# A change to a kernel

A Trainium2 kernel in Tile. Each change is traced through the code before it is run; then its result is given, and at the end why.

## The inputs

From the reference program:

~~~python
D_MODEL = 1024
BATCH = 1
SEQ = 2048
DEPTH = 1
N_HEADS_ATTN = 8
HEAD_DIM = 64
ATTN_WIDTH = N_HEADS_ATTN * HEAD_DIM
IDX_HEADS = 8
IDX_DIM = 32
TOPK_MAX = 256
Q_BLOCK = 128
CONV_WIDTH = D_MODEL - ATTN_WIDTH
CONV_GROUPS = 8
CONV_K = 3
MIX_WIDTH = ATTN_WIDTH + CONV_WIDTH
ROPE_THETA = 500000.0
ROPE_DIM = HEAD_DIM // 4
D_FF = ((-(-8 * D_MODEL // 3)) + 255) // 256 * 256
DEEPNORM_ALPHA = (2.0 * DEPTH) ** 0.25
DEEPNORM_BETA = (8.0 * DEPTH) ** -0.25
EPS = 1e-5
NEG_INF = -1e30
IN_SPLITS = (ATTN_WIDTH, HEAD_DIM, HEAD_DIM, IDX_HEADS * IDX_DIM, IDX_DIM, IDX_HEADS,
             CONV_WIDTH, CONV_WIDTH, CONV_WIDTH)
IN_COLS = sum(IN_SPLITS)
kernel_name = "hymba_dsa_shortconv_deepnorm_adaln"
_drawn_inputs = setup_inputs
def setup_inputs(seed: int = 0) -> dict:
    key = jax.random.key(seed)
    ks = jax.random.split(key, 17)
    n = jax.random.normal
    f32 = jnp.float32
    L = DEPTH
    return {
        "x": n(ks[0], (BATCH, SEQ, D_MODEL), f32),
        "c": n(ks[1], (BATCH, D_MODEL), f32),
        "w_ada": n(ks[2], (L, D_MODEL, 6 * D_MODEL), f32) * (D_MODEL ** -0.5),
        "b_ada": n(ks[3], (L, 6 * D_MODEL), f32) * 0.02,
        "w_in": n(ks[4], (L, D_MODEL, IN_COLS), f32) * (D_MODEL ** -0.5),
        "conv_w": n(ks[5], (L, CONV_K, CONV_WIDTH), f32) * (CONV_K ** -0.5),
        "attn_norm_g": 1.0 + 0.1 * n(ks[6], (L, ATTN_WIDTH), f32),
        "conv_norm_g": 1.0 + 0.1 * n(ks[7], (L, CONV_WIDTH), f32),
        "w_out": n(ks[8], (L, MIX_WIDTH, D_MODEL), f32) * (MIX_WIDTH ** -0.5) * DEEPNORM_BETA,
        "ln1_g": 1.0 + 0.1 * n(ks[9], (L, D_MODEL), f32),
        "ln1_b": 0.02 * n(ks[10], (L, D_MODEL), f32),
        "w_gate": n(ks[11], (L, D_MODEL, D_FF), f32) * (D_MODEL ** -0.5),
        "w_up": n(ks[12], (L, D_MODEL, D_FF), f32) * (D_MODEL ** -0.5),
        "w_down": n(ks[13], (L, D_FF, D_MODEL), f32) * (D_FF ** -0.5) * DEEPNORM_BETA,
        "ln2_g": 1.0 + 0.1 * n(ks[14], (L, D_MODEL), f32),
        "ln2_b": 0.02 * n(ks[15], (L, D_MODEL), f32),
    }
def setup_inputs(seed=0):
    import zlib
    import numpy as np
    out = dict(_drawn_inputs(seed))
    spreads = {}
    factors = {'conv_norm_g': 2.842, 'ln1_b': 2.831, 'ln2_b': 2.878, 'attn_norm_g': 2.959}
    for name, (base, spread) in spreads.items():
        noise = np.random.default_rng([zlib.crc32(name.encode()), seed]).standard_normal(out[name].shape)
        drawn = base * np.exp(spread * noise) if base else spread * noise
        out[name] = __import__('jax').numpy.asarray(drawn.astype(out[name].dtype))
    for name, factor in factors.items():
        out[name] = (out[name] * factor).astype(out[name].dtype)
    return out
~~~

## The kernel

This version passes the check below. Parts that the changes do not touch are left out, as marked.

~~~python
import math
from contextlib import ExitStack
from statistics import NormalDist
import numpy as np
import concourse.bass as bass
import concourse.tile as tile
from concourse import mybir
from concourse._compat import with_exitstack
F32 = mybir.dt.float32
F16 = mybir.dt.float16
BF16 = mybir.dt.bfloat16
I32 = mybir.dt.int32
# ... lines 13 to 15 left out
PSUM = bass.MemoryType.PSUM
DRAM = bass.MemoryType.DRAM
P = 128
D = 1024
S = 2048
NB = S // P
KT = D // P
NCH = 4
CH = 512
H = 8
DH = 64
# ... lines 27 to 30 left out
NF = DFF // P
NP = NF // 2
HM = (1, 2, 6, 5, 7, 3, 4)
# ... lines 34 to 37 left out
WS = 64.0
SS2 = 2.0 ** 80
WI_SCALE = float(np.float32(IH ** -0.5 * ID ** -0.5)) * SS2
# ... lines 41 to 46 stand in the diff
BG0 = 0
# ... lines 48 to 54 stand in the diff
def MDMA(nc): return nc.gpsimd.dma_start
LASTG = [(10, 1)]
VP = []
def GDMA(nc): return nc.sync.dma_start
MB = 4
PB = 5
# ... lines 61 to 81 left out
C_ID = 0
C_BLK = 128
C_MASK = 256
# ... lines 85 to 90 left out
C_IOTA = C_EXP + NB
C_DELTA = C_IOTA + 8
C_END = C_DELTA + 8
def constants():
# ... lines 95 to 97 left out
    t[:, C_BLK:C_BLK + P] = (p[:, None] // DH == p[None, :] // DH) / DH
    t[:, C_MASK:C_MASK + P] = np.where(p[None, :] > p[:, None], NEG, 0.0)
    inv = (500000.0 ** (-(np.arange(0, 16, 2) / 16))).astype(np.float32)
    ang = (np.arange(S, dtype=np.float32)[:, None] * inv[None, :]).astype(np.float64)
# ... lines 102 to 110 left out
            t[r, C_Z + b] = z
            t[r, C_SL + b] = 1.0 / (n * nd.pdf(z))
            t[r, C_N + b] = n
# ... lines 114 to 120 stand in the diff
def ties():
    return np.broadcast_to(-(np.arange(S) + 1).astype(np.float16), (P, S)).copy()
def rsqrt(V, pool, dst, src, eps):
    n = dst.shape[1]
# ... lines 125 to 128 left out
    V.tensor_scalar(v, src, eps, None, op0=ALU.add)
    V.tensor_scalar(i, v.bitcast(I32), 1, None, op0=ALU.logical_shift_right)
# ... lines 131 to 133 left out
        V.tensor_tensor(a, y, y, op=ALU.mult)
        V.tensor_tensor(a, a, v, op=ALU.mult)
        V.scalar_tensor_tensor(dst if k == 2 else y, a, 1.5, y, op0=ALU.add, op1=ALU.mult)
@with_exitstack
def body(ctx: ExitStack, tc: tile.TileContext, A, out, dbg=None, force=False):
    nc = tc.nc
    V, S_, G, T = nc.vector, nc.scalar, nc.gpsimd, nc.tensor
    dma = nc.sync.dma_start
    dbg = dbg or {}
    def dram(name, shape, dt):
        pool = ctx.enter_context(tc.tile_pool(name="d_" + name, bufs=1, space=DRAM))
        return pool.tile(shape, dt, name=name)
    qi_d = [dram(f"qi_d{b}", [P, IH * P], F16) for b in range(NB)]
    q_d = [dram(f"q_d{b}", [P, H * P], F16) for b in range(NB)]
# ... lines 148 to 150 left out
    xn_d = [dram(f"xn_d{b}", [P, D], F32) for b in range(NB)]
    h2_d = [dram(f"h2_d{b}", [P, KT * P], F32) for b in range(NB)]
    t_d = {m: dram(f"t_d{m}", [P, 2, 4, CH], F16) for m in HM[3:]}
    g_d2 = [{m: dram(f"gg_d{g}_{m}", [P, 4, NP, 2, P], F16) for m in HM} for g in range(2)]
    cp = ctx.enter_context(tc.tile_pool(name="cp", bufs=1))
    attn = ctx.enter_context(ExitStack())
    kp = attn.enter_context(tc.tile_pool(name="kp", bufs=1))
    ct = kp.tile([P, C_END], F32, name="ct")
    ident = ct[:, C_ID:C_ID + P]
    ident16 = cp.tile([P, P], F16, name="ident16")
    ones = cp.tile([P, P], F32, name="ones")
    G.memset(ones, 1.0)
    epst = cp.tile([P, 1], F32, name="epst")
    G.memset(epst, EPS)
    pp = cp.tile([P, 92], F32, name="pp")
    dma(pp, A["perpart"])
# ... lines 167 to 170 left out
    g_d = [dram(f"g_d{i}", [P, D], F32) for i in range(2)]
    k1T = kp.tile([P, S], F16, name="k1T")
    k2T = kp.tile([72, S], F16, name="k2T")
# ... lines 174 to 181 stand in the diff
    def tbank():
        return psf.tile([P, 1024], F16, tag="b", name="tb", bufs=4)
    p1 = ExitStack()
    wp = p1.enter_context(tc.tile_pool(name="wp", bufs=1))
    start = ExitStack()
    rp0 = start.enter_context(tc.tile_pool(name="rp0", bufs=1, side="right"))
    def raw(n, name):
        return rp0.tile([P, n], F32, tag="raw", name=name, bufs=RAW0)
    def split_w(dst_hi, dst_lo, w):
        S_.activation(dst_hi, w, AF.Copy, scale=WS)
        V.scalar_tensor_tensor(dst_lo, w, WS, dst_hi, op0=ALU.mult, op1=ALU.subtract)
    w1h = wp.tile([P, KT, G1N], F16, name="w1h")
    w1l = wp.tile([P, KT, G1N], F16, name="w1l")
    def load_w1(ks):
        for k in ks:
            r = raw(G1N, f"w1r{k}")
            dma(r, A["w1"][k * P:(k + 1) * P, 0:G1N])
# ... lines 199 to 202 left out
    V.tensor_scalar(th, th, 1.0, None, op0=ALU.add)
    V.reciprocal(th, th)
    V.tensor_tensor(ca, th, cc, op=ALU.mult)
    def ada_acc(j, hh):
        acc = rp0.tile([P, CH], F32, tag="ada", name=f"ada{j}{hh}", bufs=2)
        for kt in range(KT):
            w = raw(CH, f"wa{j}{hh}_{kt}")
            dma(w, A["w_ada"][kt * P:(kt + 1) * P, j * D + hh * CH:j * D + (hh + 1) * CH])
            if kt == 0:
                V.tensor_scalar(acc, w, ca[:, 0:1], 0.0, op0=ALU.mult, op1=ALU.add)
            else:
                V.scalar_tensor_tensor(acc, w, ca[:, kt:kt + 1], acc, op0=ALU.mult, op1=ALU.add)
# ... lines 215 to 219 left out
    def ada_rest():
        for j in (3, 4, 2, 5):
            for hh in range(2):
                cs = slice(j * D + hh * CH, j * D + (hh + 1) * CH)
                acc = vp.tile([P, CH], F32, tag="ada", name=f"ada{j}{hh}", bufs=1)
                for kt in range(KT):
                    w = vp.tile([P, CH], F32, tag="cr", name="wa", bufs=3)
                    dma(w, A["w_ada"][kt * P:(kt + 1) * P, cs])
                    if kt == 0:
                        G.tensor_scalar(acc, w, ca[:, 0:1], 0.0, op0=ALU.mult, op1=ALU.add)
                    else:
                        G.tensor_scalar(w, w, ca[:, kt:kt + 1], 0.0, op0=ALU.mult, op1=ALU.add)
                        G.tensor_tensor(acc, acc, w, op=ALU.add)
                    if kt % 2:
# ... lines 234 to 238 left out
                else:
                    bb = vp.tile([P, CH], F32, tag="cr", name=f"adab{j}{hh}", bufs=3)
                    dma(bb, A["b_ada"][0:1, cs].broadcast_to([P, CH]))
                    T.matmul(ps, ones, acc, start=True, stop=True)
                    V.tensor_tensor(bb, ps, bb, op=ALU.add)
                    dma(g_d[j == 5][:, hh * CH:(hh + 1) * CH], bb)
# ... lines 245 to 250 left out
    def new_h(c):
        return [hp.tile([P, KT, CH], F16, name=f"{x}{c}") for x in ("hi", "lo")]
    def make_h(c):
        hi, lo = new_h(c)
        for k in range(KT):
            r = wp.tile([P, CH], F32, tag="xr", name=f"xr{c}_{k}", bufs=XR)
            dma(r, A["xT"][k * P:(k + 1) * P, c * CH:(c + 1) * CH])
            modulate(r, k)
# ... lines 259 to 264 stand in the diff
        load_w1(ks)
        for j, dst in ((0, sh1[hh]), (1, sc1[hh])):
            pa = psf.tile([P, 1024], F32, tag="x", name="pa", bufs=2)
            ada_col(pa, ada_acc(j, hh), j, hh * 4, 4, dst, float(j))
        for k in ks:
            r = raw(CH, f"xr0_{k}")
            dma(r, A["xT"][k * P:(k + 1) * P, 0:CH])
            modulate(r, k)
            hi, lo = hts[0]
            S_.activation(hi[:, k], r, AF.Copy)
            (V if k % 2 else G).tensor_tensor(lo[:, k], r, hi[:, k], op=ALU.subtract)
# ... lines 276 to 281 stand in the diff
            for a, b in ((hi, wh), (hi, wl), (lo, wh)):
                T.matmul(ps, a[:, k, tsl], b[:, k, wsl], start=n == 0, stop=n == 3 * KT - 1)
                n += 1
    start.close()
    tks = ExitStack()
    tk = tks.enter_context(tc.tile_pool(name="tk", bufs=1, side="right", reuse_waits="tile"))
    tb_ = front.enter_context(tc.tile_pool(name="tb_", bufs=1, side="right", reuse_waits="tile"))
    tie = tb_.tile([P, S], F16, name="tie")
    dma(tie, A["ties"])
    kiT = tb_.tile([P, S], F16, name="kiT")
    wis = tb_.tile([P, NB, IH], F32, name="wis")
    def rope(E, pool, t16, nh, b):
        cosb = ct[:, C_ROPE_C + b * 16:C_ROPE_C + (b + 1) * 16].unsqueeze(1).broadcast_to([P, nh, 16])
        sinb = ct[:, C_ROPE_S + b * 16:C_ROPE_S + (b + 1) * 16].unsqueeze(1).broadcast_to([P, nh, 16])
# ... lines 296 to 299 left out
        E.tensor_tensor(t16[:, :, 0:8], ra[:, :, 0:8], rb[:, :, 8:16], op=ALU.subtract)
        E.tensor_tensor(t16[:, :, 8:16], ra[:, :, 8:16], rb[:, :, 0:8], op=ALU.add)
    def proj1(b):
        hi, lo = hts[b // 4]
        tsl = slice((b % 4) * P, (b % 4 + 1) * P)
        bsl = slice(b * P, (b + 1) * P)
        ps = bank()
        project(ps[:, 0:G1N], hi, lo, tsl, w1h, w1l, slice(0, G1N))
        t1 = wp.tile([P, G1N], F32, tag="t1", name=f"t1_{b}", bufs=2)
        S_.activation(t1, ps[:, 0:G1N], AF.Copy, scale=1.0 / WS)
        R = t1[:, 0:320].rearrange("p (h d) -> p h d", d=32)
        rope(getattr(nc, ROPE1), wp, R[:, :, 0:16], 10, b)
# ... lines 312 to 314 left out
        kb = R[:, 8:9].broadcast_to([P, 2, ID])
        V.tensor_copy(kd[:, :, 0], kb)
        V.tensor_tensor(kd[:, :, 1], kb, kd[:, :, 0], op=ALU.subtract)
        kk = t1[:, 288:352]
        k1 = ks[:, 128:256].rearrange("p (u d) -> p u d", u=2)
        V.tensor_copy(k1, kk.unsqueeze(1).broadcast_to([P, 2, DH]))
        V.tensor_tensor(ks[:, 256:320], kk, ks[:, 128:192], op=ALU.subtract)
        G.memset(ks[:, 320:328], 1.0)
# ... lines 323 to 325 left out
        for _ in range(SKEW):
# ... lines 327 to 351 left out
        ps = bank()
# ... lines 353 to 366 left out
        ps = psf.tile([P, 1024], F32, tag="x", name="xs", bufs=2)
# ... lines 368 to 391 left out
    def topk(blocks, scs):
# ... lines 393 to 411 left out
        tcur, lo, hi = sm("tc", 2), sm("lo", 2), sm("hi", 2)
# ... lines 413 to 417 left out
        V.tensor_tensor(a, sd, cst(C_Z), op=ALU.mult)
        V.tensor_tensor(t, a, mu, op=ALU.add)
# ... lines 420 to 494 left out
    early = len(GROUPS)
# ... lines 496 to 569 left out
        for _ in range(n):
# ... lines 571 to 579 left out
        live = []
# ... lines 581 to 593 left out
    wqp = p4.enter_context(tc.tile_pool(name="wqp", bufs=1, side="right", reuse_waits="tile"))
# ... lines 595 to 608 left out
    wca = p2.enter_context(tc.tile_pool(name="wca", bufs=1, reuse_waits="tile"))
# ... lines 610 to 618 left out
    qp = p3.enter_context(tc.tile_pool(name="qp", reuse_waits="tile", bufs=1))
    wcs = []
    for i in run_jobs([projq(b, *hts[b // 4]) for b in range(NB)], QPULL):
        if i == 4:
            wcs.append(load_wc(0, wca, lambda: qp.tile([P, CH], F32, tag="qr", name="qr", bufs=3)))
    p3.close()
    p4.close()
    vp = p2.enter_context(tc.tile_pool(name="vp", reuse_waits="tile", bufs=1))
# ... lines 627 to 630 left out
    def conv(c, t, hi, lo, wh, wl):
        pss = []
        for j in (1, 2, 0):
# ... lines 634 to 643 left out
            if j == 2:
                u = cv("u", F32, CH + 2)
                G.tensor_copy(u[:, 0:2], halo[:, t])
                V.scalar_tensor_tensor(u[:, 2:], ps, 1.0 / WS, g, op0=ALU.mult, op1=ALU.mult)
                G.tensor_copy(halo[:, t], u[:, CH:])
# ... lines 649 to 657 left out
        T.matmul(pv, ct[:, C_BLK:C_BLK + P], g, start=True, stop=True)
        S_.activation(g, pv, AF.Ln, bias=epst)
        S_.activation(g, g, AF.Exp, scale=-0.5)
        G.tensor_tensor(y, y, g, op=ALU.mult)
# ... lines 662 to 664 left out
        G.tensor_tensor(m[:, :, 1], y4, m[:, :, 0], op=ALU.subtract)
# ... lines 666 to 668 left out
    for t in range(4):
        for c in range(NCH):
            if c == 1 and t < 3:
                wcs.append(load_wc(t + 1, wca if t % 2 else vp, lambda: vp.tile([P, CH], F32, tag="cr", name="cr", bufs=3)))
            g = conv(c, t, *hts[c], *wcs[t])
            for j in range(3):
                next(g)
                if j == 0 and prev is not None:
                    for _ in prev:
                        pass
                pull(YPULL)
                next(ada, None)
            prev = g
    for _ in prev:
        pass
    for _ in ada:
        pass
# ... lines 686 to 707 stand in the diff
                    wol = ap.tile([P, KT, D], F16, name="wol")
                G.tensor_scalar(r, r, nrmg[:, k:k + 1], 0.0, op0=ALU.mult, op1=ALU.add)
                G.tensor_tensor(r, r, g1b, op=ALU.mult)
                split_w(woh[:, k], wol[:, k], r)
            V.tensor_tensor(sa, ln1g, sc2e, op=ALU.mult)
            V.tensor_tensor(sb, ln1b, sc2e, op=ALU.mult)
            V.tensor_tensor(sb, sb, sh2e, op=ALU.add)
# ... lines 715 to 725 stand in the diff
                if b:
                    G.memset(u[:, 0:P], 0.0)
                G.tensor_copy(u[:, b * P:n_all], u01)
            return qst, q2, u
        def maxima(b, qst, q2, u):
            n_all = (b + 1) * P
            nck = (n_all + 511) // 512
            mp = ap.tile([P, H, 4], F32, tag="mp", name=f"mp{b}", bufs=2)
            for h in range(H):
                for j in range(nck):
                    w = min(512, n_all - j * 512)
                    ps = mbank()
                    T.matmul(ps[:, 0:w], qst[:, h], k1T[:, j * 512:j * 512 + w], start=True, stop=True)
# ... lines 739 to 743 left out
            G.memset(mx[:, 0:64], 0.0)
            if nck > 1:
                V.tensor_reduce(mx[:, 64:72], mp[:, :, 0:nck], axis=AX.X, op=ALU.max)
            else:
# ... lines 748 to 756 stand in the diff
            parts = []
            for g in range(2):
                hs = slice(g * 4, g * 4 + 4)
                pl_ = psa.tile([P, CH], F32, tag="l", name="l", bufs=LB)
# ... lines 761 to 772 stand in the diff
            for h in range(H):
                g, hh = h // 4, h % 4
                ph, pr = parts[g]
                o = po[:, g, hh * 65:hh * 65 + 65]
                lhs = ph[:, hh * P:(hh + 1) * P]
                T.matmul(o, lhs, vst[:, kt, 64:129], start=kt == 0 and hh == 0, stop=False)
# ... lines 779 to 788 stand in the diff
            V.tensor_tensor(ms[:, 1], o3[:, :, 64], o3[:, :, 64], op=ALU.mult)
# ... lines 790 to 796 stand in the diff
            yield
# ... lines 798 to 805 stand in the diff
            yield
            z = ap.tile([P, D], F32, tag="z", name=f"z{b}", bufs=1)
            st = ap.tile([P, 2, 6], F32, tag="st", name=f"st{b}", bufs=2)
            for hh in range(2):
# ... lines 810 to 812 left out
                for k in (4, 5, 6, 7, 0, 1, 2, 3):
                    hi = ah[:, k] if k < 4 else mc[:, k - 4, 0]
                    lo = al[:, k] if k < 4 else mc[:, k - 4, 1]
                    for a, w in ((hi, woh), (hi, wol), (lo, woh)):
# ... lines 817 to 826 left out
            V.tensor_scalar(z, z, mv[:, 0:1], rs, op0=ALU.subtract, op1=ALU.mult)
            dma(xn_d[b], z)
# ... lines 829 to 831 left out
            for hh in range(2):
                ps = mbank()
                for k in range(4):
                    T.transpose(ps[:, k * P:(k + 1) * P], z[:, (hh * 4 + k) * P:(hh * 4 + k + 1) * P], ident)
                for k in range(4):
                    kk = hh * 4 + k
                    S_.activation(h2[:, kk], ps[:, k * P:(k + 1) * P], AF.Identity, scale=sa[:, kk:kk + 1],
                                  bias=sb[:, kk:kk + 1])
                yield
# ... lines 841 to 846 stand in the diff
                    next(job[0])
                    n -= 1
                    job[1] -= 1
                except StopIteration:
                    job[0] = None
        steps = [(p, b, kt) for p, b in enumerate(ORDER) for kt in range(b + 1)]
        held, peaks, tiles_, outs_, mixes = {}, {}, {}, {}, []
        def peak(p):
            if p < NB:
                b = ORDER[p]
                while background is not None and any(b in g for g in LATE) and b not in settled:
                    next(background)
# ... lines 859 to 912 stand in the diff
        for _ in range(FILL[0]):
            next(fill, None)
        advance(mixes[0], TAIL)
        for _ in range(FILL[1]):
            next(fill, None)
        advance(mixes[0], 999)
        for _ in fill:
            pass
# ... lines 921 to 939 stand in the diff
    temps = Ring("t", [P, CH], F32)
    prods = Ring("th", [P, CH], F32)
    outs = Ring("st", [P, 4, 2, P], F16)
    def left(E, a, y, m):
        if m == 6:
            E.tensor_tensor(a[0], a[0], a[2], op=ALU.subtract)
            E.tensor_tensor(y, a[3], a[0], op=ALU.subtract)
            return y
        if m == 5:
            E.tensor_tensor(a[2], a[2], a[3], op=ALU.add)
        if m == 3:
            E.tensor_tensor(a[1], a[1], y, op=ALU.subtract)
        return a[{1: 0, 7: 0, 2: 1, 3: 1, 5: 2, 4: 3}[m]]
    def right(E, b, y, m):
        if m == 7:
            E.tensor_tensor(y, b[3], b[1], op=ALU.subtract)
            return y
        if m == 5:
            E.tensor_tensor(b[1], b[1], b[0], op=ALU.subtract)
        if m == 6:
            E.tensor_tensor(b[0], y, b[0], op=ALU.add)
        if m == 4:
            E.tensor_tensor(b[2], b[2], b[0], op=ALU.subtract)
        return b[{1: 0, 6: 0, 5: 1, 2: 2, 4: 2, 3: 3}[m]]
    RIGHT = (1, 7, 5, 6, 2, 4, 3)
    MATS = ("wg", "wu")
    def raw_w(mat, p, r, hh):
# ... lines 967 to 1000 stand in the diff
            yield
    HT = [{}, {}]
    def prep_h(grp):
        for i in range(4):
            b = []
            for k in range(2):
                for t in range(2):
                    x = raws(f"hr{grp}{i}{t}{k}")
                    dma(x, h2_d[grp * 8 + t * 4 + i][:, k * CH:(k + 1) * CH])
                    b.append(x)
            y = sums(f"yh{grp}{i}")
            for m in RIGHT:
                x = right(G, b, y, m)
                kept = HT[grp].get(m)
                if kept is None:
                    o = outs(f"ht{grp}{i}_{m}").rearrange("p a x t -> p (a x t)").rearrange("p (x n) -> p x n", x=2)
                    hi, lo = o[:, 0], o[:, 1]
                else:
                    hi, lo = (kept[:, z, i].rearrange("p k t -> p (k t)") for z in range(2))
                S_.activation(hi, x, AF.Copy)
                V.tensor_tensor(lo, x, hi, op=ALU.subtract)
                if kept is None:
                    dma(t_d[m][:, :, i], o)
                yield
    def held_h(pool, grp, ms):
        for m in ms:
            HT[grp][m] = pool.tile([P, 2, 4, 4, P], F16, name=f"h{grp}_{m}")
    fe = [None]
    early_h = [None]
    W0 = {}
    def after_late():
# ... lines 1032 to 1038 stand in the diff
            for _ in late[0]:
                pass
            tks.close()
            fe[0] = ff.enter_context(tc.tile_pool(name="fe", bufs=1, side="right", reuse_waits="tile"))
            for r, n in ((wring, 8), (raws, 6), (sums, 2), (temps, 2), (prods, 1), (outs, 2)):
                r.add(fe[0], n)
            early_h[0] = ff.enter_context(ExitStack())
            pool = early_h[0].enter_context(tc.tile_pool(name="feh", bufs=1, side="right", reuse_waits="tile"))
            held_h(pool, 0, HM[:3])
# ... lines 1048 to 1053 left out
    def gated(dst, y, x):
        if x == 0:
            S_.activation(dst, y, AF.Tanh, scale=0.5 / WS)
# ... lines 1057 to 1075 stand in the diff
        x4 = x.rearrange("p (a t) -> p a t", t=P)
# ... lines 1077 to 1097 stand in the diff
                    V.tensor_tensor(u[x], ps, u[x], op=ALU.add)
                else:
                    y = v[x] if m == 3 else u[x]
                    V.tensor_tensor(y, ps, y, op=ALU.add)
                gated(gm, y, x)
                yield
            if m == 7:
                g[3] = gm
                put_g(p, grp, 4, gm)
            if m == 3:
                g[2] = gm
                y2 = sums(f"yg{grp}{p}")
                for q in (6, 7, 5):
                    put_g(p, grp, q, left(V if (p, grp) in LASTG else G, g, y2, q))
            if m == 4:
                g[1] = gm
                for q in (2, 3):
# ... lines 1115 to 1129 stand in the diff
        V.tensor_reduce(fl, fx, axis=AX.X, op=ALU.add)
        pf = bank_()
        T.matmul(pf[0:1, 0:1], fl, ones[:, 0:1], start=True, stop=True)
        V.tensor_scalar(fi, pf[0:1, 0:1], 1.0 if force else 0.0, 1.0, op0=ALU.add, op1=ALU.min)
        yield from head(bank_)
    tc_ = tks.enter_context(tc.tile_pool(name="tc_", bufs=1, side="right", reuse_waits="tile"))
    late[0] = late_topk(tc_)
    ahead = after_late()
    attention(ahead, at_block, unsettled)
# ... lines 1139 to 1145 stand in the diff
            for _ in head(lambda: ps2.tile([P, CH], F32, tag="f", name="f", bufs=4)):
                pass
    attn.close()
    psb = ctx.enter_context(tc.tile_pool(name="psb", reuse_waits="tile", bufs=1, space=PSUM))
# ... lines 1150 to 1165 stand in the diff
    def wd_slots(R):
        for n in range(24):
            yield R.tile([P, 2, CH], F16, name=f"wdr{n}")
        for n in range(8):
            yield wring(f"wdw{n}")
        for n in range(2):
            yield outs(f"wdt{n}").rearrange("p a x t -> p (a x t)").rearrange("p (x n) -> p x n", x=2)
        n = 0
        while True:
            yield fo[0].tile([P, 2, CH], F16, name=f"wdo{n}")
            n += 1
    def prep_wd():
        R = ff.enter_context(tc.tile_pool(name="fw", bufs=1, side="right", reuse_waits="tile"))
        gpool[0] = R
        slots = wd_slots(R)
        for p in range(NP):
            b = []
            for r in range(2):
                for hh in range(2):
                    x = raws(f"wd{p}_{r}{hh}")
                    dma(x, A["wd"][2 * p + r][:, hh * CH:(hh + 1) * CH])
                    b.append(x)
            y = sums(f"yd{p}")
            for m in RIGHT:
                x = right(V if p in VP else G, b, y, m)
                w = next(slots)
# ... lines 1192 to 1195 left out
    fo = [None]
    gpool = [None]
    pwd = prep_wd()
# ... lines 1199 to 1218 stand in the diff
                    pass
            if p == NP - 1 and grp == 0:
# ... lines 1221 to 1232 stand in the diff
                                 ("l2b", A["ln2_b"], None), ("g2b", g_d[1], None)):
            rows[name] = []
            for hh in range(2):
                t_ = prods("l1g0") if (name, hh) == ("l1g", 0) else fo[0].tile([P, CH], F32, name=f"{name}{hh}")
                dma(t_, src[0:1, hh * CH:(hh + 1) * CH].broadcast_to([P, CH]))
                if scale is not None:
                    V.tensor_scalar(t_, t_, scale, None, op0=ALU.mult)
                rows[name].append(t_)
    def second_norm(b, z, st):
# ... lines 1242 to 1247 left out
        for hh in range(2):
# ... lines 1249 to 1251 left out
            (V if b == NB - 1 else G).tensor_tensor(z[hh], z[hh], rows["l2b"][hh], op=ALU.add)
            dma(out[b * P:(b + 1) * P, ns], z[hh])
    PIECES = ((0, 4), (4, 8), (8, 11))
    def down(q, m, ps, p0, p1_):
        g = gpool[0].tile([P, 4, 2, P], F16, tag="gi", name=f"gi{q}_{m}{p0}", bufs=4)[:, 0:p1_ - p0]
        dma(g, g_d2[q // 4][m][:, q % 4, p0:p1_])
        for p in range(p0, p1_):
            while (HM[-1], p) not in wd_tiles or (HM[-2], p) not in wd_tiles:
                next(pwd)
            for n, (x, y) in enumerate(((0, 0), (0, 1), (1, 0))):
                T.matmul(ps, g[:, p - p0, x], wd_tiles[m, p][:, y], start=p == 0 and n == 0,
                         stop=p == NP - 1 and n == 2)
    for q in range(8):
        blocks = (q // 4 * 8 + q % 4, q // 4 * 8 + q % 4 + 4)
        banks = {}
        if q == 0:
            banks = {m: fbank() for m in HM}
            for piece in PIECES:
                for m in HM:
                    down(q, m, banks[m], *piece)
            load_rows()
        z = [raws(f"z{q}{k}") for k in range(4)]
        u = temps(f"du{q}")
        sts = [fo[0].tile([P, 2, 6], F32, tag="st6", name=f"fst{b}", bufs=3) for b in blocks]
        for m in HM:
# ... lines 1277 to 1289 left out
            if k is not None:
                b, hh = blocks[k // 2], k % 2
                E = V if (q, m) == (7, 4) else G
# ... lines 1293 to 1301 left out
def general_topk(tc, A, s_d, u_d):
    nc = tc.nc
    V, G, dma = nc.vector, nc.gpsimd, nc.sync.dma_start
    with tc.tile_pool(name="gp", bufs=2) as gp:
# ... lines 1306 to 1371 left out
~~~

## The check

Each version is built for the chip and then run in the instruction-level simulator with its race detector on. The run must end, and the outputs must be finite and agree with the reference within bounds. A version can fail by a data race, a semaphore race, a deadlock, NaN or inf, wrong values, a read of memory that it has not written, or a refusal by the build. The simulator fills memory that was never written with NaN and refuses most reads of bytes that still belong to an earlier tile. Tile gives a tile its slot at its first write; tiles of one tag take their slots in the order in which the code first writes them, while other ready work may be reordered; a deadlock over slots is found when the kernel is built.

## Change 1, to the kernel above

~~~diff
--- before.py
+++ after.py
@@ -41,6 +41,13 @@
 TGT = 252.0
 NITER = 9
 SKEW = 1
+I4S = False
+DVB = ()
+DVK = 0
+PW = PV = PF = PM = None
+BGP = None
+MXP = 400
+QN = 8
 GROUPS = [(2, 3, 4, 5), (6, 7, 8), (9, 10)]
 LATE = [(11, 12, 13), (14, 15)]
 BG = 1
@@ -48,7 +55,7 @@
 TAIL = 10
 HEAD = 2
 FILL = [2, 1]
-ORDER = [2, 4, 7, 0, 10, 1, 9, 3, 8, 5, 6, 11, 12, 13, 14, 15]
+ORDER = [2, 4, 7, 0, 10, 1, 9, 3, 8, 5, 6, 11, 13, 12, 15, 14]
 KEEP = 3
 LAG = 2
 LB = 2
@@ -114,7 +121,7 @@
     t[:, C_EXP:C_EXP + NB] = (np.arange(NB) + 1) * P - TOPK
     t[:, C_IOTA:C_IOTA + 8] = np.arange(1, 9)
     for r in range(8):
-        t[64 + r, C_DELTA + r] = 1.0
+        t[64 + r, C_DELTA + r] = -1.0
     return t
 def bits():
     return np.broadcast_to((1 << np.arange(30, -1, -1)).astype(np.int32), (P, 31)).copy()
@@ -174,8 +181,8 @@
     vst = kp.tile([P, NB, 129], F16, name="vst")
     flag = kp.tile([P, NB], F32, name="flag")
     front = ExitStack()
-    hp = front.enter_context(tc.tile_pool(name="hp", bufs=1))
-    psf = front.enter_context(tc.tile_pool(name="psf", bufs=1, space=PSUM))
+    hp = front.enter_context(tc.tile_pool(reuse_waits="tile", name="hp", bufs=1))
+    psf = front.enter_context(tc.tile_pool(reuse_waits="tile", name="psf", bufs=1, space=PSUM))
     ca = cp.tile([P, KT], F32, name="ca")
     def bank():
         return psf.tile([P, CH], F32, tag="b", name="b", bufs=4)
@@ -259,6 +266,9 @@
             S_.activation(hi[:, k], r, AF.Copy)
             G.tensor_tensor(lo[:, k], r, hi[:, k], op=ALU.subtract)
         return hi, lo
+    i1 = kp.tile([P, P], BF16, name="i1")
+    i4 = i1.unsqueeze(1).broadcast_to([P, 4, P])
+    u01 = kp.tile([P, P], BF16, name="u01")
     hts = [new_h(0)]
     for hh in range(2):
         ks = range(hh * 4, hh * 4 + 4)
@@ -276,6 +286,8 @@
         if hh == 0:
             dma(ct, A["const"])
             V.tensor_copy(ident16, ident)
+            G.tensor_copy(i1, ident)
+            G.tensor_copy(u01, ct[:, C_MASK:C_MASK + P])
     def project(ps, hi, lo, tsl, wh, wl, wsl):
         n = 0
         for k in range(KT):
@@ -686,22 +698,41 @@
     pull(100000)
     p2.close()
     front.close()
-    def attention(background=None, at_block=None, at_end=None):
-        at = ExitStack()
+    class Ring:
+        def __init__(self, tag, shape, dt):
+            self.tag, self.shape, self.dt, self.slots, self.i = tag, shape, dt, [], 0
+        def add(self, pool, n):
+            self.i = len(self.slots)
+            self.slots += [(pool, n)] * n
+        def drop(self, pool):
+            self.slots = [x for x in self.slots if x[0] is not pool]
+            self.i = 0
+        def __call__(self, name):
+            pool, n = self.slots[self.i % len(self.slots)]
+            self.i += 1
+            return pool.tile(self.shape, self.dt, tag=self.tag, name=name, bufs=n)
+    def attention(background=None, at_block=None, at_end=None, slim=False):
+        keep, lag, pb_, look, two, three = (1, 0, 1, 0, 1, 1) if slim else (KEEP, LAG, PB, 2, 2, 3)
+        at, aw = ExitStack(), ExitStack()
         ap = at.enter_context(tc.tile_pool(name="ap", reuse_waits="tile", bufs=1))
+        aq = [None]
+        qsts, q2s, uas = Ring("qst", [P, H, P], F16), Ring("q2", [72, H, P], F16), Ring("ua", [P, S], BF16)
+        for r in (qsts, q2s, uas):
+            r.add(ap, 1)
+        def open_aq():
+            aq[0] = aw.enter_context(tc.tile_pool(name="aq", reuse_waits="tile", bufs=1))
+            if look:
+                for r in (qsts, q2s, uas):
+                    r.add(aq[0], look)
         psa = at.enter_context(tc.tile_pool(name="psa", reuse_waits="tile", bufs=1, space=PSUM))
         psm = at.enter_context(tc.tile_pool(name="psm", reuse_waits="tile", bufs=1, space=PSUM))
         def mbank():
             return psm.tile([P, CH], F32, tag="m", name="m", bufs=MB)
-        i4 = ap.tile([P, 4, P], BF16, name="i4")
-        V.tensor_copy(i4, ident.unsqueeze(1).broadcast_to([P, 4, P]))
-        u01 = ap.tile([P, P], BF16, name="u01")
-        V.tensor_copy(u01, ct[:, C_MASK:C_MASK + P])
         def out_weights():
             g1b = ap.tile([P, D], F32, tag="z", name="g1b", bufs=1)
             dma(g1b, g_d[0])
             for k in range(KT):
-                r = ap.tile([P, D], F32, tag="x", name="wr", bufs=KEEP)
+                r = ap.tile([P, D], F32, tag="x", name="wr", bufs=keep)
                 dma(r, A["w_out"][k * P:(k + 1) * P])
                 if k == 0:
                     woh = ap.tile([P, KT, D], F16, name="woh")
@@ -715,11 +746,11 @@
             return woh, wol
         def loads(b):
             n_all = (b + 1) * P
-            qst = ap.tile([P, H, P], F16, tag="qst", name=f"qst{b}", bufs=3)
+            qst = qsts(f"qst{b}")
             dma(qst.rearrange("p h t -> p (h t)"), q_d[b])
-            q2 = ap.tile([72, H, P], F16, tag="q2", name=f"q2_{b}", bufs=3)
+            q2 = q2s(f"q2_{b}")
             dma(q2[0:64].rearrange("p h t -> p (h t)"), q_d[b][0:64])
-            u = ap.tile([P, S], BF16, tag="ua", name=f"ua{b}", bufs=3)
+            u = uas(f"ua{b}")
             if b >= 2:
                 dma(u[:, 0:n_all], u_d[b - 2])
             else:
@@ -748,9 +779,9 @@
                 V.tensor_copy(mx[:, 64:72], mp[:, :, 0])
             pm = mbank()
             T.transpose(pm[0:72, 0:P], mx, ident)
-            for h in range(H):
-                V.tensor_scalar(q2[64:72, h], pm[64:72, 0:P], ct[64:72, C_DELTA + h:C_DELTA + h + 1], -1.0,
-                                op0=ALU.mult, op1=ALU.mult)
+            for h in range(0, H, QN):
+                V.tensor_tensor(q2[64:72, h:h + QN], pm[64:72, 0:P].unsqueeze(1).broadcast_to([8, QN, P]),
+                                ct[64:72, C_DELTA + h:C_DELTA + h + QN].unsqueeze(2).broadcast_to([8, QN, P]), op=ALU.mult)
             yield
         def weigh(b, kt, qst, q2, u):
             ksl = slice(kt * P, (kt + 1) * P)
@@ -761,12 +792,12 @@
                 T.matmul(pl_, k1T[:, ksl], qst[:, hs], start=True, stop=False)
                 T.matmul(pl_, u[:, ksl], i4, start=False, stop=False)
                 T.matmul(pl_, k2T[:, ksl], q2[:, hs], start=False, stop=True)
-                p32 = ap.tile([P, CH], F32, tag="p32", name="p32", bufs=PB)
-                ph = ap.tile([P, CH], F16, tag="ph", name="ph", bufs=2 * LAG + 2)
-                pr = ap.tile([P, CH], F16, tag="pr", name="pr", bufs=2 * LAG + 2)
+                p32 = aq[0].tile([P, CH], F32, tag="p32", name="p32", bufs=pb_)
+                ph = aq[0].tile([P, CH], F16, tag="ph", name="ph", bufs=2 * lag + 2)
+                pr = aq[0].tile([P, CH], F16, tag="pr", name="pr", bufs=2 * lag + 2)
                 S_.activation(p32, pl_, AF.Exp, scale=DH ** -0.5)
                 S_.activation(ph, p32, AF.Copy)
-                G.tensor_tensor(pr, p32, ph, op=ALU.subtract)
+                (V if g and b in DVB and kt >= DVK else G).tensor_tensor(pr, p32, ph, op=ALU.subtract)
                 parts.append((ph, pr))
             return parts
         def values(b, kt, po, *parts):
@@ -779,10 +810,10 @@
                 T.matmul(o[:, 0:64], lhs, vst[:, kt, 0:64], start=False, stop=False)
                 T.matmul(o, pr[:, hh * P:(hh + 1) * P], vst[:, kt, 64:129], start=False, stop=kt == b and hh == 3)
         def finish(b, po):
-            ov = ap.tile([P, 2, 4, 65], F32, tag="ov", name=f"ov{b}", bufs=2)
+            ov = aq[0].tile([P, 2, 4, 65], F32, tag="ov", name=f"ov{b}", bufs=two)
             S_.activation(ov, po[:, :, 0:260].rearrange("p g (h d) -> p g h d", d=65), AF.Copy)
             o3 = ov.rearrange("p g h d -> p (g h) d")
-            sq = ap.tile([P, H, DH], F32, tag="asq", name=f"asq{b}", bufs=1)
+            sq = aq[0].tile([P, H, DH], F32, tag="asq", name=f"asq{b}", bufs=1)
             V.tensor_tensor(sq, o3[:, :, 0:64], o3[:, :, 0:64], op=ALU.mult)
             ms = ap.tile([P, 2, H], F32, tag="ms", name=f"ms{b}", bufs=2)
             V.tensor_reduce(ms[:, 0], sq, axis=AX.X, op=ALU.add)
@@ -790,7 +821,7 @@
             V.scalar_tensor_tensor(ms[:, 0], ms[:, 1], EPS * DH, ms[:, 0], op0=ALU.mult, op1=ALU.add)
             V.tensor_scalar(ms[:, 1], ms[:, 0], 1.0 / DH, None, op0=ALU.mult)
             rsqrt(V, ap, ms[:, 0], ms[:, 1], 0.0)
-            on = ap.tile([P, H, DH], F32, tag="on", name=f"on{b}", bufs=3)
+            on = ap.tile([P, H, DH], F32, tag="on", name=f"on{b}", bufs=three)
             V.tensor_tensor(on, o3[:, :, 0:64], ms[:, 0].unsqueeze(2).broadcast_to([P, H, DH]), op=ALU.mult)
             return on
         def mix(b, on, x, mc):
@@ -798,8 +829,8 @@
             pt = mbank()
             for k in range(4):
                 T.transpose(pt[:, k * P:(k + 1) * P], on[:, 2 * k:2 * k + 2].rearrange("p h d -> p (h d)"), ident)
-            ah = ap.tile([P, 4, P], F16, tag="ah", name=f"ah{b}", bufs=2)
-            al = ap.tile([P, 4, P], F16, tag="al", name=f"al{b}", bufs=2)
+            ah = ap.tile([P, 4, P], F16, tag="ah", name=f"ah{b}", bufs=two)
+            al = ap.tile([P, 4, P], F16, tag="al", name=f"al{b}", bufs=two)
             p4 = pt.rearrange("p (k t) -> p k t", t=P)
             S_.activation(ah, p4, AF.Copy)
             V.tensor_tensor(al, p4, ah, op=ALU.subtract)
@@ -841,6 +872,14 @@
             dma(h2_d[b], h2.rearrange("p k t -> p (k t)"))
             yield
         MIXN = 15
+        def at_(x):
+            return ExitStack() if x is None else tc.high_priority(offset=x)
+        def urgent(job, n):
+            if MXP is None:
+                advance(job, n)
+            else:
+                with tc.high_priority(offset=MXP):
+                    advance(job, n)
         def advance(job, n):
             while n > 0 and job[0] is not None:
                 try:
@@ -859,54 +898,67 @@
                 held[p] = loads(b)
                 peaks[p] = [maxima(b, *held[p]), H * ((b + 4) // 4) + 1]
         peak(0)
-        advance(peaks[0], 999)
-        peak(1)
+        urgent(peaks[0], 999)
         sa = ap.tile([P, KT], F32, name="sa")
         sb = ap.tile([P, KT], F32, name="sb")
         woh, wol = out_weights()
-        for i in range(len(steps) + LAG):
+        open_aq()
+        if look:
+            peak(1)
+        for i in range(len(steps) + lag):
             if i < len(steps):
                 p, b, kt = steps[i]
                 left = b - kt
                 if kt == 0:
-                    while mixes and mixes[0][2] <= p - KEEP:
+                    while mixes and mixes[0][2] <= p - keep:
                         advance(mixes.pop(0), 999)
-                    peak(p + 2)
-                    advance(peaks.pop(p), 999)
+                    if look or p:
+                        peak(p + look)
+                    urgent(peaks.pop(p), 999)
                     if at_block is not None:
                         at_block(p)
-                    mc = ap.tile([P, 4, 2, P], F16, tag="mc", name=f"mc{b}", bufs=KEEP)
+                    mc = ap.tile([P, 4, 2, P], F16, tag="mc", name=f"mc{b}", bufs=keep)
                     dma(mc, m_d[b // 4][:, b % 4])
-                    x = ap.tile([P, D], F32, tag="x", name=f"x{b}", bufs=KEEP)
+                    x = ap.tile([P, D], F32, tag="x", name=f"x{b}", bufs=keep)
                     dma(x, A["x"][b * P:(b + 1) * P])
                     outs_[p] = x, mc
-                tiles_[i] = weigh(b, kt, *held[p])
-            if i >= LAG:
-                pp_, pb, pk = steps[i - LAG]
+                with at_(PW):
+                    tiles_[i] = weigh(b, kt, *held[p])
+            if i >= lag:
+                pp_, pb, pk = steps[i - lag]
                 if pk == 0:
                     po = psa.tile([P, 2, CH], F32, tag="o", name=f"o{pb}", bufs=1)
-                values(pb, pk, po, *tiles_.pop(i - LAG))
+                with at_(PV):
+                    values(pb, pk, po, *tiles_.pop(i - lag))
                 if pk == pb:
                     held.pop(pp_)
-                    mixes.append([mix(pb, finish(pb, po), *outs_.pop(pp_)), MIXN, pp_])
+                    with at_(PF):
+                        on_ = finish(pb, po)
+                    mixes.append([mix(pb, on_, *outs_.pop(pp_)), MIXN, pp_])
             if i < len(steps):
                 if background is not None and i >= BG0:
                     for _ in range(BG):
-                        next(background, None)
+                        if BGP is None:
+                            next(background, None)
+                        else:
+                            with tc.high_priority(offset=BGP):
+                                next(background, None)
                 near, far = peaks.get(p + 1), peaks.get(p + 2)
                 if near is not None:
                     n = -(-near[1] // max(left - EARLY, 1))
                     if far is not None:
                         n = max(n, -(-(near[1] + far[1]) // max(left + ORDER[p + 1] - EARLY, 1)))
                     k = min(n, near[1]) if near[0] is not None else 0
-                    advance(near, k)
+                    urgent(near, k)
                     if far is not None and n > k:
-                        advance(far, n - k)
+                        urgent(far, n - k)
                 for _ in range(MIXR[min(len(mixes), 3)]):
                     if mixes:
-                        advance(mixes[0], 1)
+                        with at_(PM):
+                            advance(mixes[0], 1)
                         if mixes[0][0] is None:
                             mixes.pop(0)
+        aw.close()
         fill = at_end(mbank) if at_end is not None else iter(())
         while len(mixes) > 1:
             advance(mixes.pop(0), 999)
@@ -921,19 +973,6 @@
         at.close()
     late = [None]
     ff = ctx.enter_context(ExitStack())
-    class Ring:
-        def __init__(self, tag, shape, dt):
-            self.tag, self.shape, self.dt, self.slots, self.i = tag, shape, dt, [], 0
-        def add(self, pool, n):
-            self.i = len(self.slots)
-            self.slots += [(pool, n)] * n
-        def drop(self, pool):
-            self.slots = [x for x in self.slots if x[0] is not pool]
-            self.i = 0
-        def __call__(self, name):
-            pool, n = self.slots[self.i % len(self.slots)]
-            self.i += 1
-            return pool.tile(self.shape, self.dt, tag=self.tag, name=name, bufs=n)
     wring = Ring("w", [P, 2, CH], F16)
     raws = Ring("fr", [P, CH], F32)
     sums = Ring("ws", [P, CH], F32)
@@ -967,34 +1006,24 @@
         t = raws(f"{mat}{p}_{r}{hh}")
         dma(t, A[mat][2 * p + r][:, hh * CH:(hh + 1) * CH])
         return t
-    def prep_w(p, W, ops, early=True):
-        R = {}
+    BLOCKS = ((0, 0), (0, 1), (1, 0), (1, 1))
+    def prep_w(p, W, ops=HM, first=BLOCKS, then={}):
+        R, Y = {}, {}
         def load(r, hh):
             for mat in MATS:
                 R[mat, r, hh] = raw_w(mat, p, r, hh)
-        if early is None:
-            load(0, 1)
-            load(0, 0)
-            load(1, 0)
-        elif early is True:
-            for r, hh in ((0, 0), (0, 1), (1, 0), (1, 1)):
-                load(r, hh)
-        else:
-            for m, r, hh in ((5, 0, 0), (7, 1, 0), (3, 1, 1), (4, 0, 1)):
-                early(m)
-                load(r, hh)
+        for rh in first:
+            load(*rh)
         yield
-        Y = {}
         for m in HM:
-            if m == 6 and early is None:
-                load(1, 1)
+            if m in then:
+                load(*then[m])
             for mat in MATS:
-                if m == 6:
+                if m == 6 and len(ops) > 1:
                     Y[mat] = sums(f"y{mat}{p}")
-                if m not in ops and m != 6:
+                elif m not in ops:
                     continue
-                a = [R.get((mat, r, hh)) for r in range(2) for hh in range(2)]
-                x = left(G, a, Y.get(mat), m)
+                x = left(G, [R.get((mat, *rh)) for rh in BLOCKS], Y.get(mat), m)
                 if m in ops:
                     W[mat, m] = w = wring(f"w{mat}{p}_{m}")
                     split_w(w[:, 0], w[:, 1], x)
@@ -1032,7 +1061,7 @@
         yield from late[0]
         while fe[0] is None:
             yield
-        yield from prep_w(0, W0, (1, 2, 6, 5), early=None)
+        yield from prep_w(0, W0, (1, 2, 6, 5), ((0, 1), (0, 0), (1, 0)), {6: (1, 1)})
         yield from prep_h(0)
     def at_block(p):
         if p == NB - 3:
@@ -1057,19 +1086,22 @@
             V.scalar_tensor_tensor(dst, dst, 1.0, y, op0=ALU.add, op1=ALU.mult)
         else:
             V.scalar_tensor_tensor(dst, dst, 0.5 / WS / WS, y, op0=ALU.mult, op1=ALU.mult)
-    def hidden1(bank_, W, h, u, g11, space):
-        for m in HM[:3]:
+    def hidden1(bank_, W, h, u, v, g11, space):
+        for m in HM[:4]:
             for x, mat in enumerate(MATS):
                 ps = bank_()
                 multiply(ps, W[mat, m], h[m])
                 if m == 1:
                     S_.activation(u[x], ps, AF.Copy)
                 elif m == 2:
-                    c = space(x)
+                    c = space("c", x)
                     V.tensor_tensor(c, ps, u[x], op=ALU.add)
                     gated(g11, c, x)
+                elif m == 6:
+                    V.tensor_tensor(u[x], ps, u[x], op=ALU.add)
                 else:
-                    V.tensor_tensor(u[x], ps, u[x], op=ALU.add)
+                    v[x] = space("v", x)
+                    V.tensor_tensor(v[x], ps, u[x], op=ALU.add)
                 yield
     def put_g(p, grp, m, x):
         o = outs(f"go{grp}{p}_{m}")
@@ -1077,21 +1109,14 @@
         S_.activation(o[:, :, 0], x4, AF.Copy)
         (V if (p, grp) in LASTG else G).tensor_tensor(o[:, :, 1], x4, o[:, :, 0], op=ALU.subtract)
         GDMA(nc)(g_d2[grp][m][:, :, p], o)
-    def hidden2(bank_, W, h, u, g11, p, grp):
-        v = {}
+    def hidden2(bank_, W, h, u, v, g11, p, grp):
         g = [g11, None, None, None]
         put_g(p, grp, 1, g11)
-        for m in HM[3:]:
-            if m != 5:
-                gm = prods(f"g{grp}{p}_{m}")
+        for m in HM[4:]:
+            gm = prods(f"g{grp}{p}_{m}")
             for x, mat in enumerate(MATS):
                 ps = bank_()
                 multiply(ps, W[mat, m], h[m])
-                if m == 5:
-                    v[x] = temps(f"v{grp}{p}_{x}")
-                    V.tensor_tensor(v[x], ps, u[x], op=ALU.add)
-                    yield
-                    continue
                 if m == 7:
                     y = temps(f"c{grp}{p}_{x}")
                     V.tensor_tensor(y, ps, v[x], op=ALU.add)
@@ -1115,15 +1140,26 @@
                     put_g(p, grp, q, left(V if (p, grp) in LASTG else G, g, y2, q))
     heads = {}
     def head(bank_):
-        if "u" not in heads:
-            heads["u"] = [temps(f"u{x}") for x in range(2)]
-            heads["g"] = prods("g11")
-            heads["x"] = sums("x11")
-        yield from hidden1(bank_, W0, HT[0], heads["u"], heads["g"], lambda x: heads["x"])
+        yield from hidden1(bank_, W0, HT[0], heads["u"], heads["v"], heads["g"],
+                           lambda k, x: heads["x"] if k == "c" else heads["v"][x])
     fi = cp.tile([1, 1], I32, name="fi")
+    few_s = ff.enter_context(ExitStack())
     def unsettled(bank_):
         for _ in ahead:
             pass
+        heads["u"] = [temps(f"u{x}") for x in range(2)]
+        heads["g"] = prods("g11")
+        heads["x"] = sums("x11")
+        held_h(early_h[0].enter_context(tc.tile_pool(name="fel", bufs=1, side="right", reuse_waits="tile")), 0, HM[3:])
+        few = few_s.enter_context(tc.tile_pool(name="few", bufs=1, side="right", reuse_waits="tile"))
+        heads["v"] = [few.tile([P, CH], F32, name=f"v{x}") for x in range(2)]
+        wring.add(few, 4)
+        for m in HM[3:]:
+            dma(HT[0][m].rearrange("p x a k t -> p (x a k t)"), t_d[m].rearrange("p x a n -> p (x a n)"))
+        for _ in prep_w(0, W0, (7, 3), ((0, 0), (1, 0), (1, 1)), {3: (0, 1)}):
+            pass
+        return flags(bank_)
+    def flags(bank_):
         fl = cp.tile([P, 1], F32, name="fl")
         fx = cp.tile([P, NB - 2], F32, name="fx")
         V.tensor_tensor(fx, flag[:, 2:], ct[:, C_EXP + 2:C_EXP + NB], op=ALU.not_equal)
@@ -1139,7 +1175,7 @@
     rv = nc.values_load(fi[0:1, 0:1], min_val=0, max_val=1)
     with tc.If(rv > 0):
         general_topk(tc, A, s_d, u_d)
-        attention()
+        attention(slim=True)
         for _ in prep_h(0):
             pass
         with tc.tile_pool(name="ps2", bufs=1, space=PSUM) as ps2:
@@ -1150,16 +1186,11 @@
     def fbank():
         return psb.tile([P, CH], F32, tag="f", name="f", bufs=8)
     hid = ExitStack()
-    late_h = early_h[0].enter_context(tc.tile_pool(name="fel", bufs=1, side="right", reuse_waits="tile"))
-    held_h(late_h, 0, HM[3:])
     fp = hid.enter_context(tc.tile_pool(name="fp", reuse_waits="tile", bufs=1))
     held_h(fp, 1, HM)
-    extra = ((wring, 6), (raws, 2), (sums, 2), (temps, 6), (prods, 4), (outs, 4))
-    for r, n in extra:
+    for r, n in ((wring, 2), (raws, 2), (sums, 2), (temps, 4), (prods, 4), (outs, 4)):
         r.add(fp, n)
-    def load_t(m):
-        dma(HT[0][m].rearrange("p x a k t -> p (x a k t)"), t_d[m].rearrange("p x a n -> p (x a n)"))
-    for _ in prep_w(0, W0, (7, 3, 4), load_t):
+    for _ in prep_w(0, W0, (4,), ((1, 1),)):
         pass
     Ws = W0
     wd_tiles = {}
@@ -1199,20 +1230,20 @@
     second = prep_h(1)
     for p in range(NP):
         nxt = {}
-        pw = prep_w(p + 1, nxt, HM) if p + 1 < NP else iter(())
+        pw = prep_w(p + 1, nxt) if p + 1 < NP else iter(())
         for grp in range(2):
             if p == 0 and grp == 0:
-                u, g11 = heads["u"], heads["g"]
+                u, v, g11 = heads["u"], heads["v"], heads["g"]
             else:
-                u = [temps(f"u{grp}{p}_{x}") for x in range(2)]
+                u, v = [temps(f"u{grp}{p}_{x}") for x in range(2)], {}
                 g11 = prods(f"g11_{grp}{p}")
-                for i, _ in enumerate(hidden1(fbank, Ws, HT[grp], u, g11, lambda x: temps(f"c11{grp}{p}_{x}"))):
+                for i, _ in enumerate(hidden1(fbank, Ws, HT[grp], u, v, g11, lambda k, x: temps(f"{k}h{grp}{p}_{x}"))):
                     if grp == 1 and i % 2:
                         if i == 1:
                             next(pw, None)
                         next(pw, None)
-            for i, _ in enumerate(hidden2(fbank, Ws, HT[grp], u, g11, p, grp)):
-                if grp == 1 and i % 2:
+            for i, _ in enumerate(hidden2(fbank, Ws, HT[grp], u, v, g11, p, grp)):
+                if grp == 1 and i % 2 and p:
                     next(pw, None)
             if p == 0 and grp == 0:
                 for _ in second:
@@ -1221,12 +1252,18 @@
                 early_h[0].close()
                 for _ in range(24):
                     next(pwd)
+        if p == 0:
+            few_s.close()
+            fq = hid.enter_context(tc.tile_pool(name="fq", reuse_waits="tile", bufs=1))
+            wring.slots[8:12] = [(fq, 4)] * 4
+            temps.add(fq, 2)
         for _ in pw:
             pass
         Ws = nxt
     hid.close()
-    for r, _ in extra:
+    for r in (wring, raws, sums, temps, prods, outs):
         r.drop(fp)
+        r.drop(fq)
     fo[0] = ctx.enter_context(tc.tile_pool(name="fo", reuse_waits="tile", bufs=1))
     def load_rows():
         for name, src, scale in (("l1g", A["ln1_g"], ALPHA * WS), ("l1b", A["ln1_b"], ALPHA * WS), ("l2g", A["ln2_g"], None),
~~~

### Trace

**Step 1. The hunks in order.**
- New constants: `MXP=400`, `QN=8`, empty `DVB`, and None priorities.
- `ORDER` now ends 11, 13, 12, 15, 14.
- `C_DELTA` becomes −1.
- `hp` and `psf` get `reuse_waits`.
- `i1` and `u01` move into `kp`, and `i4` becomes a stride-0 view.
- `Ring` moves up. `attention` gains `slim` and a second pool `aq`; qst/q2/ua become rings.
- The eight `tensor_scalar` calls on `q2[64:72]` become one `tensor_tensor`.
- p32, ph, pr, ov and asq move to `aq`.
- Peaks run under `high_priority`, and `aw.close()` comes before the fill.
- `prep_w` takes `first` and `then`.
- `hidden1` covers m=1,2,6,5 and `hidden2` covers 7,3,4; v is made in `hidden1`.
- `unsettled` opens `fel` and `few`, and prepares W0 for 7 and 3.
- `fp` rings shrink: wring 6 to 2, temps 6 to 4.
- After p=0, `few` closes and `fq` adds 4 wring and 2 temps.

**Step 2. The delta product.** Before: pm·1·(−1). Now `pm[64:72, 0:P]` broadcast to [8,8,128], times ct with −1 on the diagonal. The values agree except for the sign of zeros. One input is PSUM and one SBUF; the PSUM page allows VectorE one PSUM tensor input. The output is f16 in SBUF. Both inputs start at partition 64. It is legal.

**Step 3. `i1` and `u01`: written before the first read?** `G.tensor_copy(i1, ident)` follows `dma(ct, A["const"])` in the hh=0 trip, SBUF to SBUF, so GpSimd may do it. `kp` lives until `attn.close()`, after the slim attention. `i4` has dims [P,4,P] as before, and only the middle step is 0. This closes.

**Step 4. New order.** p=12 now peaks block 15 instead of 14, and p=11 peaks block 12 instead of 13. Each pair stays in one `LATE` group, so `settled` is met at the same p. `at_block(13)` comes after `peak(15)`, so both late groups are done when `tks` closes.

**Step 5. qst ring.** `add(ap,1)` gives slot 0, used by p=0. `add(aq,2)` sets i=1. Then p=1 and p=2 use aq, p=3 uses ap, p=4 uses aq. When p+2 is loaded, all `weigh` calls of p−1 have been written. Slim uses one slot, and `peak(p)` runs at kt=0 after the previous block. With lag 0, `values` pops the tile just made. With keep 1, mix p−1 ends before x of p. This closes.

**Step 6. Space at `unsettled`.** `aq` in bytes: qst 4096, q2 4096, ua 8192, p32 10240, ph 6144, pr 6144, ov 4160, asq 2048; total 45120. New on the right: `fel` 4×8192 = 32768, `few` 4096 + 8192 = 12288; total 45056. It fits in what `aw.close()` frees, by 64 bytes. Slim takes 18432 out of `ap` (x 8192, mc 4096, on 4096, ah and al 2048) and needs 10272 of `aq`, so it is smaller than the full `ap`. `fq` is 8192 + 4096 = 12288, exactly what `few` returns. The room for `general_topk` cannot be formed from the printed lines.

**Step 7. `prep_w`.** First call: blocks (0,1),(0,0),(1,0), then (1,1) at m=6, giving 8 wring tiles in `fe`. Second call, ops (7,3): m=6 still changes a[0] and makes y; 5 is skipped; 7 returns a[0]; 3 loads (0,1) and subtracts y. These are right, with 4 tiles in `few`. Third call, (4,): a[3] is raw (1,1), 2 tiles in `fp`. Does `x11` collide with the two y tiles in `sums`? It is first written later, in `head`, after the y tiles can be released. HT[0][5] is loaded from `t_d` before `head` reads it.

**Step 8. wring at p=0.** The first yield follows the loads, then there is one yield per m. `hidden1` of grp 1 calls `next(pw)` at i=1 (twice), 3, 5, 7: loads, 1, 2, 6, 5, so ring indices 14 to 21, that is slots 0 to 7. `hidden2` makes no call since p is 0. Then slots 8–11 become `fq` before 7 and 3 are prepared. This agrees.

**Step 9. temps at p=0, index by index.** `fe` gives slots 0 and 1; `heads["u"]` takes both, so i=2. Adding `(temps, 4)` from `fp` makes slots 2–5, with i=2.
- grp 0 `hidden2`, m=7: `y = temps(...)` takes 2 and 3, both `fp`.
- grp 1 `u = [temps(...)...]`: 4 and 5, both `fp`.
- grp 1 `space("c", x)`: 6 and 7 mod 6 = 0 and 1, `fe`.
- grp 1 `space("v", x)`: 2 and 3, `fp`, reusing the grp 0 y slots.
- grp 1 `hidden2`, m=7 y: 4 and 5, `fp`.

Pool `fp` has `bufs=4` for tag "t". When the last y is to be written, `fp` holds u0, u1, v0, v1. The free slots are in `fe`, but the ring names `fp`. `temps.add(fq, 2)` comes only after both groups of p=0.

**Step 10. Can u or v be released first, by reordering?**
- v: at m=3, `y = v[x] if m == 3 else u[x]` with `V.tensor_tensor(y, ps, y...)` overwrites v[x]. At m=7, `V.tensor_tensor(y, ps, v[x], op=ALU.add)` reads v[x] first. So the m=3 write must follow the m=7 instruction, which waits for its slot. v cannot go first.
- u: the last reader is `gated(gm, y, x)` at m=4. The m=4 addition itself does not read the m=7 y. But gm must be written. prods: `heads["g"]` is slot 0 in `fe`; grp 0 takes 1, 2, 3; grp 1 g11 takes 4, gm7 takes 0 (`fe`), gm3 takes 1, gm4 takes 2, the last two in `fp`. Tiles of one tag are first written in code order, so gm4 follows gm3. gm3 is written from v after the m=3 addition, which follows the m=7 read of v, which waits for a slot in `fp`.

The cycle: y(m=7) waits for a u slot; u waits for gm4; gm4 waits for gm3; gm3 waits for the m=3 update of v; that waits for y(m=7). No instruction outside it frees an `fp` "t" slot.

**Step 11. Against the earlier sizes.** With 2 + 6 temps a group took exactly eight: u, c, v, y, each in its own slot. For p≥1 the new version has eight again. Only group 1 of p=0 has six slots for eight calls, with y falling on u's slots.

**Step 12. Remaining places.** `high_priority(offset=400)` changes order only, and first writes of a tag keep code order. On the right side, `few` is the top when it closes. `r.drop(fp)` and `r.drop(fq)` leave `fe` slots only. In the conditional block all HT[0] tiles are held, so `prep_h(0)` writes them directly.

**Step 13. Weighing.** Values and legality hold in the printed lines. The slot cycle in the temps ring of pool `fp` at p=0, grp=1, m=7 exists on every schedule that keeps first-write order, and would be found at the build. What remains uncertain is room for `general_topk`, and whether the builder lets gm4 overtake gm3. The forecast is a deadlock over slots.

Verdict before the run: it deadlocks (chance of passing: 12 in 100).

### Result

The version deadlocked.

~~~text
DeadlockException: Deadlock detected!
Tile wwg2_1_30296 (needed by I-30297, InstActivation from kernel.py::198) is waiting for a slot of tag 'w' of pool 'fe' (bufs=8); all of that tag's slots are held by wwg1_1_29714, wwg1_2_29753, wwg1_5_29830, wwg1_6_29790, wwu1_1_29717, wwu1_2_29756, wwu1_5_29834, wwu1_6_29796.
Tile c10_0_29855 (needed by I-29856, InstTensorTensor from kernel.py::1122) is waiting for a slot of tag 't' of pool 'fp' (bufs=4); all of that tag's slots are held by u10_0_29667, u10_1_29668, vh10_0_29812, vh10_1_29827.
Tile wg3_00_30858 (needed by I-30859, InstDMACopy from kernel.py::1007) is waiting for a slot of tag 'fr' of pool 'fe' (bufs=6); all of that tag's slots are held by wg2_00_30280, wg2_01_30284, wg2_10_30288, wu2_00_30282, wu2_01_30286, wu2_10_30290.
Tile wg3_11_30870 (needed by I-30871, InstDMACopy from kernel.py::1007) is waiting for a slot of tag 'fr' of pool 'fp' (bufs=2); all of that tag's slots are held by wg2_11_30292, wu2_11_30294.
Tile wwg2_4_30557 (needed by I-30558, InstActivation from kernel.py::198) is waiting for a slot of tag 'w' of pool 'fp' (bufs=2); all of that tag's slots are held by wwg1_4_29988, wwu1_4_29991.
Tile f_30121 (needed by I-30122, InstMatmult from kernel.py::1081) is waiting for a slot of tag 'f' (without tag= or offset=, a tile's tag is its name) of pool 'psb' (bufs=8); all of that tag's slots are held by f_29842, f_29860, f_29882, f_29898, f_29930, f_29946, f_30086, f_30101.
If the tiles on a line above must be live at the same time, raise bufs= for their tag or give some of them another tag.
  line 1405, in kernel: with tile.TileContext(nc, schedule_with_timeline_sim=True) as tc:
~~~

## Trying a fix

Steps 9 and 10 found it: `c10_0` is the m=7 y of p=0, grp=1, and pool `fp` (`bufs=4`) holds `u10_0`, `u10_1`, `vh10_0`, `vh10_1`. The repair must name the two `fe` slots, free once `gated` has read the c tiles.

~~~diff
--- before.py
+++ after.py
@@ -1243,4 +1243,6 @@
                             next(pw, None)
                         next(pw, None)
+            if (p, grp) == (0, 1):
+                temps.i = 0
             for i, _ in enumerate(hidden2(fbank, Ws, HT[grp], u, v, g11, p, grp)):
                 if grp == 1 and i % 2 and p:
~~~

The m=7 y tiles now follow the c tiles into ring slots 0 and 1 of `fe`, whose last readers wait for no y. `temps.add(fq, 2)` then sets the index to 6, so p=1 runs u 6 and 7, c 0 and 1, v 2 and 3, y 4 and 5, without overlap. No space is added. The risk left is a fault that the deadlock hid, such as a race over the bytes of `few`; passing is more likely than not. Chance of passing: 73 in 100.

The patched version passed the check.

The run confirms that the slot cycle is gone and that no further fault shows in the check; the patched version was not run on a chip. The patch cures the fault for the check and keeps the whole change. Group 1's m=7 y at p=0 now waits for `gated` to read c. "The repair must name the two `fe` slots" is too strong: two more "t" slots in `fp` would also break the cycle, if there is room for them.

## Why change 1 failed

The deciding rule comes from the check's text: a tile takes a slot of its own tag and pool at its first write, and first writes of a tag keep code order. A free slot in another pool is therefore no help to a tile that the ring has already assigned. Before the change `(temps, 6)` with `fe`'s two gave eight slots for a group's eight requests, so y never came round to u's slots.

On a chip. The build stops while the instructions are being ordered, so no program exists and nothing reaches a chip.

The trace in hindsight. The forecast of a deadlock was right, and for the real cause; steps 9 and 10 decided it and hold. The doubt in step 13, whether the fourth product could overtake the third, is settled by the check's text: tiles of one tag take their slots in the order in which the code first writes them. The room for `general_topk`, which rested on left-out lines, is settled too, since the patched version builds. The trace named no second fault, and the run of the patched version showed none.

To carry over. When a ring's slots are split over pools and some are added only later, number every request from the split until the last slots are added and the pattern repeats. For each request, check that the tiles which then hold all the slots of its pool and tag do not all have a last reader that waits on that request.
